# A change to a kernel

A Trainium2 kernel in raw Bass. Each change is traced through the code before it is run; then its result is given, and at the end why.

## The inputs

From the reference program:

~~~python
D_MODEL = 1024
BATCH = 1
SEQ = 512
DEPTH = 2
HEAD_DIM = 64
GROUP_HEADS = 4
GROUP_WIDTH = GROUP_HEADS * HEAD_DIM
N_GROUPS = 4
MIX_WIDTH = N_GROUPS * GROUP_WIDTH
BLOCK = 128
NEG_INF = -1e30
FOX_H = GROUP_HEADS
FOX_BIAS_INIT = 3.0
MLA_H = GROUP_HEADS
MLA_Q_RANK = D_MODEL // 4
MLA_KV_RANK = D_MODEL // 8
MLA_NOPE = HEAD_DIM
MLA_ROPE = HEAD_DIM // 2
MLA_V = HEAD_DIM
ROPE_THETA = 10000.0
SB_H = GROUP_HEADS
SWA_H = GROUP_HEADS
SWA_KV_H = 2
WINDOW = 128
D_FF = ((8 * D_MODEL + 767) // 768) * 256
ALPHA = (2.0 * DEPTH) ** 0.25
BETA = (8.0 * DEPTH) ** -0.25
SPLIT_SIZES = (
    FOX_H * HEAD_DIM, FOX_H * HEAD_DIM, FOX_H * HEAD_DIM, FOX_H,
    MLA_Q_RANK, MLA_KV_RANK, MLA_ROPE,
    SB_H * HEAD_DIM, SB_H * HEAD_DIM, SB_H * HEAD_DIM,
    SWA_H * HEAD_DIM, SWA_KV_H * HEAD_DIM, SWA_KV_H * HEAD_DIM,
)
IN_WIDTH = sum(SPLIT_SIZES)
MIX_WIDTH_2 = D_MODEL
DA_WIDTH = MIX_WIDTH_2 // 2
SC_WIDTH = MIX_WIDTH_2 // 4
DA_HEAD_DIM = 64
Q_BLOCK = 128
def setup_inputs(seed=0):
    out = dict(first_inputs(seed))
    for name, value in second_inputs(seed + 1).items():
        if name != "x":
            out[name + "_2"] = value
    return out
def setup_inputs(seed=0):
    import zlib
    import numpy as np
    out = dict(_drawn_inputs(seed))
    spreads = {}
    factors = {'fox_b_f': 26.392,
     'mla_g_q': 8.0,
     'mla_g_kv': 4.183,
     'swa_sinks': 3.68,
     'mix_g': 2.832,
     'ffn1_norm_2': 4.28,
     'lam_k1_2': 5.857,
     'lam_k2_2': 8.0,
     'subln_gain_2': 20.45,
     'lru_conv_b_2': 13.626,
     'lru_ba_2': 170.939,
     'lru_bx_2': 64.0,
     'ffn2_norm_2': 6.345,
     'final_norm_2': 21.102,
     'mix_norm_2': 3.077,
     'lru_wa_2': 3.109}
    for name, (base, spread) in spreads.items():
        noise = np.random.default_rng([zlib.crc32(name.encode()), seed]).standard_normal(out[name].shape)
        drawn = base * np.exp(spread * noise) if base else spread * noise
        out[name] = __import__('jax').numpy.asarray(drawn.astype(out[name].dtype))
    for name, factor in factors.items():
        out[name] = (out[name] * factor).astype(out[name].dtype)
    return out
~~~

## The kernel

This version passes the check below. Parts that the changes do not touch are left out, as marked.

~~~python
from contextlib import ExitStack, contextmanager
import math
import numpy as np
import concourse.bass as bass
from concourse import mybir
F32 = mybir.dt.float32
F32R = mybir.dt.float32r
ALU = mybir.AluOpType
ACT = mybir.ActivationFunctionType
AX = mybir.AxisListType
P = 128
D = 1024
S = 512
DEPTH = 2
HD = 64
DC = D // P
TT = S // P
FF = 2816
FC = FF // P
# ... lines 20 to 23 left out
SLOTS = 4
UNIT = 8 * P
# ... lines 26 to 40 left out
HALVES = (slice(0, S // 2), slice(S // 2, S))
LN_HALVED = dict(ln1=DC - 2, ln2=DC - 1)
LN_LAG = 3
LN_SOURCE = dict(ln1=("wo",), ln2=("ffn", "down"))
# ... lines 45 to 49 left out
def ln_cut(s):
    return slice(0, S) if s is None else HALVES[s]
# ... lines 52 to 57 left out
FILLERS = ((("sq", 0), 0, 3), (("sk", 0), 3, 6), (("sq", 1), 6, 8), (("sk", 1), 8, 10), (("sv", 0), 10, 12),
           (("sv", 1), 12, 14), (("sv", 2), 14, 16), (("sv", 3), 16, 18), ("wk", 18, 20), (("wq", 0), 20, 22),
# ... lines 60 to 66 left out
DIFF_ITEMS = [(h, i) for h in range(4) for i in range(TT)]
DIFF_LAG = 2
DIFF_FILLERS = ((("k2", 1), 0, 2), (("q2", 2), 2, 4), (("k2", 2), 4, 6), (("q2", 3), 6, 8), (("k2", 3), 8, 10),
                (("scb", 0), 10, 13), (("scb", 1), 13, 16))
OPEN_ENDS = 3
EARLY_CHUNKS = (6, 7, 4, 5)
def diff_filler_chunks(n):
    for key, begin, end in DIFF_FILLERS:
        if begin <= n < end:
            at = [DC * k // (end - begin) for k in range(end - begin + 1)]
            return key, range(at[n - begin], at[n - begin + 1])
    return None, ()
def diff_filler_ended(n):
    return next((key for key, _, end in DIFF_FILLERS if end == n), None)
# ... lines 81 to 92 left out
    for key, begin, end in FILLERS:
# ... lines 94 to 98 left out
    return next((key for key, _, end in FILLERS if end == n), None)
# ... lines 100 to 135 left out
class Signal:
    def __init__(self, counts, sem, name, credit=0):
        self.counts, self.sem, self.name, self.credit = counts, sem, name, credit
# ... lines 139 to 146 left out
        for key in mine:
# ... lines 148 to 155 left out
        if self.here(key) in known:
            return self.here(key)
        return key if key in known else next(k for k in ((layer, DEPTH - 1, key) for layer in LAYERS) if k in known)
    def done(self, key, n=1):
        key = self.here(key)
        assert key not in self.events, (self.name, key)
        self.total += n
        self.events[key] = [self.total, {}]
        self.open[-1].append(key)
        self.counts.found[self.name] = self.events
        return self.sem, n
    def number(self, key, rounds=None):
# ... lines 168 to 175 left out
    def after(self, key, rounds=None):
        return self.sem, self.number(key, rounds)
    def before(self, key):
        return self.sem, self.number(key) - self.credit
    def carried(self, first, again):
        if not self.counts.known:
            return self.sem, 1
        layer, l = self.counts.lap
        return self.sem, self.count((layer, l - 1, again)) if l else self.number(first)
# ... lines 185 to 190 left out
def build(nc, t, known):
    counts = Counts(known)
    loop = counts.loop
    with ExitStack() as ctx:
# ... lines 195 to 200 left out
        def signal(name, credit=0):
            s = Signal(counts, ctx.enter_context(nc.semaphore(name)), name, credit)
            counts.signals.append(s)
            return s
        resid = sb("resid", [P, DC, S])
        raw = sb("raw", [P, SLOTS, UNIT])
        w_hi = sb("w_hi", [P, SLOTS, UNIT], F32R)
        w_lo = sb("w_lo", [P, SLOTS, UNIT], F32R)
# ... lines 209 to 213 left out
        zero = sb("zero", [P, 2])
# ... lines 215 to 241 left out
        mix2, mix_hi, mix_lo_place, probs2, probs2_t, t5_hi, gate_i = overlay(
# ... lines 243 to 253 left out
        def mix_lo_of(c):
            return mix_lo_heads[:, c, :] if c < 3 else mix_lo_place[:, c, :]
# ... lines 256 to 259 left out
        sb("place_of_h", [P, 2 * FC * S])
# ... lines 261 to 278 left out
        raw_in = [signal(f"raw_in{u}") for u in range(SLOTS)]
        const_in = signal("const_in")
        rel_in = signal("rel_in")
        x_in = [signal(f"x_in{c}") for c in range(DC)]
        par_in = signal("par_in")
        par2_in = signal("par2_in")
        lru_in = signal("lru_in")
        t5_out = signal("t5_out")
        out_done = signal("out_done")
        fills = signal("fills")
# ... lines 289 to 294 stand in the diff
        a_read = signal("a_read", 2)
        s_read = signal("s_read", 4)
        x_hi = signal("x_hi")
        squared = signal("squared")
        rooted = signal("rooted")
        affine = signal("affine")
        gated = signal("gated")
        act_step = signal("act_step")
        first_hi = signal("first_hi")
        v_read = signal("v_read", 2)
        end_read = signal("end_read")
        x_lo = signal("x_lo")
        value = signal("value")
        centered = signal("centered")
        scaled = signal("scaled")
        factor_ready = signal("factor_ready")
        row_max = signal("row_max")
        probs_ready = signal("probs_ready")
        added = signal("added")
        product = signal("product")
        dve_step = signal("dve_step")
# ... lines 316 to 319 left out
        def end_kept(c):
            return (end_read if c < 2 else v_read).after(("wout", c))
        block = ctx.enter_context(nc.Block())
        @block.sync
        def _(sp):
            for kind, n in HEAD:
                if kind == "x":
                    sp.dma_start(resid[:, n, :], t["x"][:, n, :]).then_inc(*x_in[n].done("x", 16))
                else:
                    sp.dma_start(raw[:, n, :], t["w_stream"][0, n]).then_inc(*raw_in[n].done("head", 16))
            with loop(sp, "stream", UNITS // SLOTS - 1) as i:
                for u in range(SLOTS):
                    sp.wait_ge(*w_split.before(("unit", u)))
                    sp.dma_start(raw[:, u, :], t["w_stream"][i + 1, u]
                                 ).then_inc(*raw_in[u].done("unit", 16))
            for s, cut in enumerate(HALVES):
# ... lines 336 to 340 left out
        def _(pool):
            pool.sem_inc(w_split.sem, SLOTS)
            w_split.done("head", SLOTS)
            pool.memset(zero[:, :], 0.0).then_inc(*fills.done("zero"))
            pool.memset(eps_column[:, :], 1e-5).then_inc(*fills.done("eps"))
            pool.memset(ones[:, :], 1.0).then_inc(*fills.done("ones"))
            pool.wait_ge(*fills.after("ones"))
# ... lines 348 to 359 stand in the diff
                pe.wait_ge(*a_read.before(key))
                return bank_a[a_read.slot(key, 2)]
            def v_bank(key):
                pe.wait_ge(*v_read.before(key))
                return bank_v[v_read.slot(key, 2)]
            def s_banks(keys):
                pe.wait_ge(*s_read.before(keys[-1]))
                return [bank_s[s_read.slot(key, 4)] for key in keys]
            def unit(key):
                pe.wait_ge(w_split.sem, w_used.number(key))
                return w_used.slot(key, SLOTS)
            def mm3(out, lhs_hi, lhs_lo, rhs_hi, rhs_lo, first, last):
                pe.matmul(out, lhs_hi, rhs_hi, start=first, stop=False)
                pe.matmul(out, lhs_hi, rhs_lo, start=False, stop=False)
                return pe.matmul(out, lhs_lo, rhs_hi, start=False, stop=last)
            def w_tile(u, k, n=P):
                return w_hi[:, u, k * n:(k + 1) * n], w_lo[:, u, k * n:(k + 1) * n]
            def project(key, bank, wait=None, hi=xn_hi, lo=xn_lo, inside={}):
                u = unit(key)
                b = bank(key)
                for c in range(DC):
                    if wait:
                        pe.wait_ge(*wait(c))
# ... lines 383 to 388 stand in the diff
            def project_rows(tag, n_units, cols):
                per = DC // n_units
                banks = []
                for n in range(n_units):
                    u = unit((tag, "unit", n))
                    for tile in range(TT):
                        if n == 0:
                            banks.append((v_bank if tile % 2 else a_bank)((tag, tile)))
                        cut = slice(tile * P, (tile + 1) * P)
                        for k in range(per):
# ... lines 399 to 404 stand in the diff
            def token_sums(key, source, n=0, bank=stat_bank):
                for tile in range(TT):
                    mm = pe.matmul(bank[:, n + tile:n + tile + 1], source[:, tile * P:(tile + 1) * P],
                                   ones[:, 0:1], start=True, stop=True, skip_group_check=True)
                mm.then_inc(*sums.done(key))
            def to_rows(out, column, tiles=TT):
                for t in range(tiles):
                    ins = pe.transpose(out[:, t * P:(t + 1) * P], small[:, column + t:column + t + 1].to_broadcast([P, P]),
                                       ident[:, :])
                return ins
# ... lines 415 to 428 left out
            def ln_stats(tag, s):
# ... lines 430 to 436 left out
                for n, sources in enumerate((of_sums, of_squares)):
                    for _, ready in sources:
                        pe.wait_ge(*ready)
                    for t in range(2):
                        column = bank_s[0][:, 4 * s + 2 * n + t:4 * s + 2 * n + t + 1]
                        tile = slice((2 * s + t) * P, (2 * s + t + 1) * P)
                        for k, (source, _) in enumerate(sources):
# ... lines 444 to 446 left out
            def ln_spread(tag, s):
                for n, name in enumerate(("rstd", "offset")):
                    pe.wait_ge(*factor_ready.after((tag, name, s)))
                    to_rows(factor_banks(s)[n][:, HALVES[1]], 16 * s + 10 + 2 * n, 2).then_inc(*sums.done((tag, name, s)))
            def out_chunks(bank, c, ks):
                u = w_used.slot(("wo", c), SLOTS)
                for k in ks:
# ... lines 454 to 459 stand in the diff
                def chunks(c, ks):
                    return out_chunks(banks[c], c, ks)
                unit(("wo", 0))
                chunks(0, range(0, 4))
                early_sums("swa", added.after(("swa", "squares")), group_squares[:, 0, :])
                unit(("wo", 1))
                banks[1] = v_bank(("wo", 1))
# ... lines 467 to 471 left out
                for c in range(OPEN_OUTS):
                    chunks(c, range(6, 8)).then_inc(*w_used.done(("wo", c)))
                for c in range(OPEN_OUTS, DC - 2):
                    u = unit(("wo", c))
                    b = v_bank(("wo", c))
                    for k in range(DC):
# ... lines 478 to 483 stand in the diff
                    for c, u in zip((DC - 2, DC - 1), used):
                        b = v_bank(("wo", c, s))
                        for k in range(DC):
                            if s == 1 and c == DC - 2 and k == 4:
                                ln_stats(tag, 0)
# ... lines 489 to 494 stand in the diff
                for s, cut in enumerate(HALVES):
                    for n in range(DC + (len(pairs) - 1) * lag):
                        for p, pair in enumerate(pairs):
# ... lines 498 to 502 left out
                            for key, bank in pair:
                                if key not in units:
# ... lines 505 to 510 stand in the diff
                            stats()
                        if spread_factors and s == 0 and n == 7:
                            spread_factors()
            def final_sums(s, opened, closed):
                for tile in (2, 3, 0, 1):
                    column, rows = final_column(tile), slice(tile * P, (tile + 1) * P)
# ... lines 517 to 525 left out
            def down(tag, norm=None, done=1):
                for c in range(DC):
                    halves = HALVES if norm and c == DC - 1 else (slice(0, S),)
                    for s, cut in enumerate(halves):
                        key = (tag, "down", c, s) if len(halves) > 1 else (tag, "down", c)
                        b = v_bank(key)
                        for f in range(FC):
                            i = c * FC + f
                            if i % 8 == 0 and s == 0:
                                unit((tag, "wd", i // 8))
                            u = w_used.slot((tag, "wd", i // 8), SLOTS)
                            if c == 0 and f < 2 * done:
                                pe.wait_ge(*x_lo.after((tag, f"h{f // 2}", f % 2)))
# ... lines 539 to 544 stand in the diff
                                mm.then_inc(*sums.done(key))
                            if s == 1 and f == 3 and norm != "final":
                                ln_stats(norm, 0)
# ... lines 548 to 557 left out
            def ffn_rest(tag, done=1):
                with loop(pe, tag, FC // 2 - done):
# ... lines 560 to 610 left out
            def pair_values(tag, p):
# ... lines 612 to 616 left out
                if (tag, p) == ("stick", 0):
                    pe.wait_ge(*v_read.after(("sv", 3)))
# ... lines 619 to 648 left out
            def swa_scores(pair, i):
                lo, n, cut = max(i - 1, 0) * P, (i + 1) * P, slice(i * P, (i + 1) * P)
# ... lines 651 to 660 left out
            def sv_chunks(tile, chunks):
                first = w_used.slot(("sv", "unit", 0), SLOTS)
                assert first + 3 <= SLOTS
                rows_hi, rows_lo = (w[:, first:first + 3, :].rearrange("p s c -> p (s c)") for w in (w_hi, w_lo))
                cut = slice(tile * P, (tile + 1) * P)
                for c in chunks:
                    if tile == 0 and c in (0, 2, 5):
                        unit(("sv", "unit", (0, 2, 5).index(c)))
# ... lines 669 to 674 stand in the diff
                        mm.then_inc(*sums.done(("sv", tile)))
            def filler(n):
                key, chunks = filler_chunks(n)
# ... lines 678 to 681 left out
                if key[0] == "sv":
                    sv_chunks(key[1], chunks)
                    return
# ... lines 685 to 690 stand in the diff
                if g == EARLY_ROWS:
                    pe.wait_ge(*s_read.after(("swa", PAIRS["swa"][1][1], TT - 1)))
                b = v_bank(("mixrow", g)) if g < EARLY_ROWS else mix_row_bank(g)
# ... lines 694 to 709 left out
            def attention():
                scores = dict(fox=fox_scores, mla=mla_scores, stick=stick_scores, swa=swa_scores)
                for n in range(len(STREAM) + TURN_LAG + 1):
# ... lines 713 to 719 left out
                    if n == len(STREAM):
                        unit(("wo", 2))
# ... lines 722 to 737 left out
            def diff():
                def scores(item):
                    h, i = item
                    n, cut = (i + 1) * P, slice(i * P, (i + 1) * P)
                    lo = max(i - 1, 0) * P
                    banks = s_banks([("diff", h, i, m) for m in range(2)])
                    for m, b in enumerate(banks):
                        pe.matmul(b[:, 0:n], mix2[half(m), h, cut], da_k[half(m), h, 0:n], start=True, stop=True)
                    for m, b in enumerate(banks):
# ... lines 747 to 760 left out
                def filler(n):
# ... lines 762 to 764 left out
                    if 0 in chunks:
                        filler_bank[key] = v_bank(key)
# ... lines 767 to 772 stand in the diff
                def end_chunks(c, ks):
                    u = w_used.slot(("wout", c), SLOTS)
                    for k in ks:
# ... lines 776 to 781 stand in the diff
                    if c < 2:
                        pe.wait_ge(*s_read.after(("diff", 3, TT - 2, 1)))
                    banks[c] = early_end_bank(c) if c < 2 else v_bank(("wout", c))
# ... lines 785 to 822 left out
                end_chunks(2, EARLY_CHUNKS)
# ... lines 824 to 829 left out
                for c in range(OPEN_ENDS):
                    end_chunks(c, (3,)).then_inc(*w_used.done(("wout", c)))
                for c in range(OPEN_ENDS, DC):
                    u = unit(("wout", c))
# ... lines 834 to 841 stand in the diff
                project_halves(((kr, c0), (c1, fk0)) if l else ((kr,), (c0,), (c1,), (fk0,)),
                               lambda c, s: x_lo.carried(("in1", c, s), ("ln2", c, s)), LN_LAG if l else HEAD_LAG,
                               *(late_half("ln2", "layer1", l - 1) if l else ()))
# ... lines 845 to 856 left out
                u = unit("uq")
                for c in range(2):
                    pe.wait_ge(*x_lo.after(("lat", c)))
                for n in range(5):
                    b = v_bank(("uq", n))
                    rows = slice(0, 96 if n < 4 else P)
                    for c in range(2):
# ... lines 864 to 869 stand in the diff
                for h in range(4):
                    b = a_bank(("uk", h))
                    cols = slice(h * HD, h * HD + P)
                    mm3(b[:, :], w_hi[:, u, cols], w_lo[:, u, cols], lat_hi[:, 2, :], lat_lo[:, 2, :],
                        True, True).then_inc(*sums.done(("uk", h)))
                for n, tiles in enumerate(UV_TILES):
                    b = a_bank(("uv", n))
# ... lines 877 to 883 stand in the diff
                project_halves([[(("ffn", "gate0", k), a_bank), (("ffn", "up0", k), v_bank)] for k in range(2)],
                               lambda c, s: x_lo.after(("ln1", c, s)), LN_LAG, *late_half("ln1", "layer1", l))
                ffn_rest("ffn")
                down("ffn", "ln2")
            for l in counts.laps("layer2"):
# ... lines 889 to 898 left out
                pe.matmul(stat_bank[:, 8:10], ones[0:HD, :], small[0:HD, 64:66], start=True, stop=True,
# ... lines 900 to 903 left out
                for c in range(2):
                    pe.wait_ge(*lru_in.after("lru_w"))
                    pe.wait_ge(*dve_step.after(("xr", c)))
                    for m, name in enumerate("ri"):
# ... lines 908 to 927 left out
        def _(act):
# ... lines 929 to 1100 left out
            def attention():
                act.wait_ge(*w_used.after("ukv"))
                act.wait_ge(*x_lo.after(("lat", 2)))
                act.wait_ge(*v_read.after(("uq", 4)))
# ... lines 1105 to 1135 left out
            act.sem_inc(a_read.sem, 2)
            act.sem_inc(s_read.sem, 4)
            act.wait_ge(*fills.after("eps"))
            act.activation(small[:, 31:32], zero[:, 0:1], ACT.Copy).then_inc(*act_step.done("copy_table"))
# ... lines 1140 to 1144 left out
            for kind, n in HEAD:
# ... lines 1146 to 1148 left out
                else:
                    act.wait_ge(*raw_in[n].after("head"))
                    act.activation(w_hi[:, n, :], raw[:, n, :], ACT.Copy).then_inc(*first_hi.done(n))
# ... lines 1152 to 1158 left out
            for l in counts.laps("layer1"):
# ... lines 1160 to 1193 left out
                for h in range(4):
                    for r, part in ((0, 2), (64, 3)):
                        ins = act.activation(aug_q[r:r + 4, h, :], work[0:4, part, :], ACT.Copy, scale=ident[0:4, h:h + 1])
                ins.then_inc(*act_step.done("aug"))
# ... lines 1198 to 1201 left out
                for n, tiles in enumerate(UV_TILES):
                    k = len(tiles)
                    act.wait_ge(*(sums.after(("uv", n)) if n < 2 else w_used.after("ukv")))
# ... lines 1205 to 1312 left out
        def _(dve):
            def v_bank(key):
                return bank_v[v_read.slot(key, 2)]
            def step(ins, key):
                ins.then_inc(*dve_step.done(key))
# ... lines 1318 to 1322 left out
            def split_lo_half(tag, c, s):
                dve.wait_ge(*x_hi.after((tag, c, s)))
                dve.tensor_tensor(xn_lo[:, c, HALVES[s]], resid[:, c, HALVES[s]], xn_hi[:, c, HALVES[s]].bitcast(F32),
                                  ALU.subtract).then_inc(*x_lo.done((tag, c, s)))
            def inverse_root(tag, groups, n, eps, source=stat_bank):
                dve.tensor_scalar(small[:, 0:groups * TT], source[:, 0:groups * TT], 1.0 / n, eps,
                                  ALU.mult, ALU.add).then_inc(*dve_step.done((tag, "var")))
                inverse(tag, groups)
            def add_pair(key, a, b):
                dve.tensor_tensor(a, a, b, ALU.add).then_inc(*added.done(key))
# ... lines 1333 to 1349 left out
            def accumulate(tag, c, out, chunk, ready=None):
                if c:
# ... lines 1352 to 1355 left out
                    dve.tensor_tensor(out, chunk(0) if c == 1 else out, chunk(c), ALU.add).then_inc(*added.done((tag, c)))
# ... lines 1357 to 1374 left out
            def first_add(c, s):
# ... lines 1376 to 1378 left out
                dve.tensor_tensor(ln_sum[:, HALVES[s]], first_place(0, s) if c == 1 else ln_sum[:, HALVES[s]],
                                  first_place(c, s), ALU.add).then_inc(*added.done(("first", c, s)))
            def norm_ln(tag, ready, last=False):
                def out_bank(c, s):
                    return out_in_scores if (tag, c) == ("ln1", 2) else v_bank(ln_key(tag, c, s))
                def base(c):
                    dve.scalar_tensor_tensor(out=resid[:, c, :], in0=resid[:, c, :], scalar=ALPHA, in1=ln_shift[:, :],
                                             op0=ALU.mult, op1=ALU.add).then_inc(*dve_step.done((tag, "base", c)))
# ... lines 1387 to 1392 left out
                def add_sum(c, s):
# ... lines 1394 to 1397 left out
                    dve.tensor_tensor(ln_sum[:, cut], (resid[:, 2, :] if c == 3 else ln_sum[:, :])[:, cut],
                                      resid[:, c, cut], ALU.add).then_inc(*added.done(ln_key(tag, c, s, tag, "sum")))
# ... lines 1400 to 1424 left out
                def split_lo_gained(c, s):
                    dve.wait_ge(*x_hi.after((tag, c, s)))
                    dve.scalar_tensor_tensor(out=xn_lo[:, c, HALVES[s]], in0=resid[:, c, HALVES[s]],
                                             scalar=col(par2, C2, "ffn1", c), in1=xn_hi[:, c, HALVES[s]].bitcast(F32),
                                             op0=ALU.mult, op1=ALU.subtract).then_inc(*x_lo.done((tag, c, s)))
# ... lines 1430 to 1452 left out
                for c in range(2):
                    dve.wait_ge(*ready(c, None))
                    dve.scalar_tensor_tensor(out=resid[:, c, :], in0=resid[:, c, :], scalar=ALPHA, in1=out_bank(c, None)[:, :],
                                             op0=ALU.mult, op1=ALU.add).then_inc(*v_read.done(ln_key(tag, c, None)))
                dve.wait_ge(*v_read.after(ln_key(tag, 1, None)))
                dve.tensor_tensor(work[:, 3, :], resid[:, 0, :], resid[:, 1, :], ALU.add).then_inc(*added.done((tag, "first")))
# ... lines 1459 to 1462 left out
                for c in range(2):
                    dve.tensor_tensor(resid[:, c, :], resid[:, c, :], ln_shift[:, :], ALU.add).then_inc(*centered.done((tag, c)))
# ... lines 1465 to 1497 left out
            def hidden_lo(tag, k, at, h):
                dve.wait_ge(*x_hi.after((tag, h, k)))
                dve.tensor_tensor(h_lo[:, at, :], work[:, 2 + k:3 + k, :], h_hi[:, at, :].bitcast(F32),
                                  ALU.subtract).then_inc(*x_lo.done((tag, h, k)))
# ... lines 1502 to 1525 left out
            def down(tag, after_chunk):
                for c in range(DC):
                    key = (tag, "down", c)
                    dve.wait_ge(*down_ready(tag, c))
                    dve.scalar_tensor_tensor(out=resid[:, c, :], in0=v_bank(key)[:, :], scalar=0.5,
                                             in1=resid[:, c, :], op0=ALU.mult, op1=ALU.add).then_inc(*v_read.done(key))
                    after_chunk(c)
            def final_norm():
                def add_half(key, cut, ready):
                    dve.wait_ge(*ready)
                    dve.scalar_tensor_tensor(out=resid[:, key[2], cut], in0=v_bank(key)[:, cut], scalar=0.5,
                                             in1=resid[:, key[2], cut], op0=ALU.mult, op1=ALU.add).then_inc(*v_read.done(key))
# ... lines 1538 to 1540 left out
                for s, cut in enumerate(HALVES):
# ... lines 1542 to 1544 left out
                    for tile in (2 * s, 2 * s + 1):
                        ins = dve.tensor_scalar(small[:, tile:tile + 1], final_column(tile), 1.0 / D, 1e-6, ALU.mult, ALU.add)
                    ins.then_inc(*dve_step.done(("final", "var", s)))
# ... lines 1548 to 1593 left out
            def keep_filler(key):
                if key[0] == "sv":
                    tile = key[1]
                    dve.wait_ge(*(sums.after(key) if tile < TT - 1 else w_used.after(("sv", "unit", 2))))
# ... lines 1598 to 1645 left out
            def mix_apply_chunk(c):
# ... lines 1647 to 1652 left out
                ins = dve.scalar_tensor_tensor(out=work[:, c % 4, :], in0=qmix[:, c, :], scalar=col(par1, C1, "mix_g", c),
                                               in1=b[:, :], op0=ALU.mult, op1=ALU.mult)
                if c % 2 == 0:
                    ins.then_inc(*value.done(("mixnorm", c)))
                else:
                    ins.then_inc(*(v_read.done(("mixrow", g)) if g < EARLY_ROWS else scaled.done(("mixnorm", c))))
# ... lines 1659 to 1667 left out
            dve.sem_inc(v_read.sem, 2)
            for kind, n in HEAD:
                if kind == "x":
                    split_lo_half("in1", n, 0)
                else:
                    dve.wait_ge(*first_hi.after(n))
                    dve.tensor_tensor(w_lo[:, n, :], raw[:, n, :], w_hi[:, n, :].bitcast(F32), ALU.subtract
                                      ).then_inc(w_split.sem, 1)
# ... lines 1676 to 1692 left out
            for l in counts.laps("layer1"):
# ... lines 1694 to 1741 left out
                for r, part in ((0, 2), (64, 3)):
                    ins = dve.tensor_scalar(aug_k[r + 32:r + 36, :], work[0:4, part, :], -1.0, None, ALU.mult)
                ins.then_inc(*dve_step.done("aug"))
                for tile in (1, 3):
                    dve.wait_ge(*(sums.after(("fv", 1)) if tile == 1 else w_used.after(("fv", "unit", 1))))
# ... lines 1747 to 1755 left out
                dve.wait_ge(*w_used.after("uq"))
                b = v_bank(("uq", 4))
                for h in range(4):
                    r = slice(h * ROPE, (h + 1) * ROPE)
                    ins = dve.tensor_tensor(work[64:96, h, :], b[r, :], rope[r, 1, :], ALU.mult)
                ins.then_inc(*v_read.done(("uq", 4)))
                dve.wait_ge(*v_read.after(("uq", 4)))
# ... lines 1763 to 1784 left out
            for l in counts.laps("layer2"):
                ffn_scaled("ffn1", "rms1", 1 if l else 2)
                down("ffn1", lambda c: gained_lo("rms2", C2["mix"], c))
                for m, (q, k) in enumerate((("lq1", "lk1"), ("lq2", "lk2"))):
                    ins = dve.tensor_tensor(small[0:HD, 64 + m:65 + m], par2[0:HD, C2[q]:C2[q] + 1],
                                            par2[0:HD, C2[k]:C2[k] + 1], ALU.mult)
                ins.then_inc(*dve_step.done("lam_products"))
# ... lines 1792 to 1804 left out
                for c in range(2):
# ... lines 1806 to 1810 left out
                    for d in (1, 2, 3):
                        ins = dve.scalar_tensor_tensor(out=xr[:, c, d:S], in0=lru_x[:, c, 0:S - d], scalar=w(3 - d),
# ... lines 1813 to 1905 left out
                dve.tensor_tensor(t5_lo[:, :, :], t5, t5_hi[:, :, :].bitcast(F32), ALU.subtract).then_inc(*dve_step.done("t5_lo"))
                def keep_value_rows(tile):
                    dve.wait_ge(*(sums.after(("v2", 1)) if tile == 1 else w_used.after(("v2", "unit", 3))))
# ... lines 1909 to 1916 left out
                for n in range(len(heads) + 1):
# ... lines 1918 to 1926 left out
                    if 1 <= n <= len(heads):
# ... lines 1928 to 1935 left out
                        dve.scalar_tensor_tensor(out=probs2[:, slot, 0:w], in0=probs2[:, slot + 1, 0:w],
                                                 scalar=small[:, 97 + k:98 + k], in1=probs2[:, slot, 0:w],
                                                 op0=ALU.mult, op1=ALU.add).then_inc(*probs_ready.done(("diff", h, i)))
# ... lines 1939 to 1956 left out
                for c in range(DC + 1):
                    if c < DC:
                        dve.wait_ge(*w_used.after(("wout", c)))
                        b = early_end_bank(c) if c < 2 else v_bank(("wout", c))
                        dve.tensor_tensor(resid[:, c, :], resid[:, c, :], b[:, :], ALU.add
                                          ).then_inc(*(end_read if c < 2 else v_read).done(("wout", c)))
# ... lines 1963 to 1973 left out
def _proj_units(w):
    return [_cols_unit(w[:, c:c + P]) for c in range(0, w.shape[1], P)]
def _row_units(w):
    per = UNIT // w.shape[1]
    return [w[n * per * P:(n + 1) * per * P].reshape(per, P, -1).transpose(1, 0, 2).reshape(P, UNIT)
            for n in range(DC // per)]
def _ffn_units(gate, up, down):
    out = []
    for g, u in zip(_proj_units(gate), _proj_units(up)):
        out += [g, u]
    tiles = down.reshape(FC, P, DC, P).transpose(1, 2, 0, 3).reshape(P, FC, UNIT)
    return out + [tiles[:, n] for n in range(FC)]
def _columns(v):
    return v.reshape(-1, P).T
def _units(a):
# ... lines 1989 to 1991 left out
    for l in range(DEPTH):
        w = a["w_in"][l]
        cut = dict(zip("fq fk fv fg cq ckv kr sq sk sv wq wk wv".split(), np.split(
# ... lines 1995 to 1999 left out
        wq = cut["wq"].reshape(D, 4, HD)[:, pairs].reshape(D, 256)
        out.append(_cols_unit(first))
        c, fk = _proj_units(np.concatenate([cut["cq"], cut["ckv"]], 1)), _proj_units(cut["fk"])
        out += [c[0], c[1], fk[0], c[2]] + _proj_units(cut["fq"]) + [fk[1]]
        out += _row_units(cut["fv"])
        uq = a["mla_w_uq"][l]
# ... lines 2006 to 2012 stand in the diff
        rows = np.concatenate([cut["sv"], cut["wv"]], 1).reshape(DC, P, 384).transpose(1, 0, 2)
        out += list(rows.reshape(P, 3, UNIT).transpose(1, 0, 2)) + _proj_units(cut["wk"]) + _proj_units(wq)
        wo = a["w_o"][l].copy()
        wo[768:] = wo[768:].reshape(4, HD, D)[pairs].reshape(256, D)
        out += _proj_units(wo) + _ffn_units(a["w_gate"][l], a["w_up"][l], a["w_down"][l])
    for l in range(DEPTH):
        q, k, v, b, c, x, lx, lg = np.split(a["w_in_2"][l], [512, 1024, 1536, 1792, 2048, 2304, 2560], axis=1)
        out += _ffn_units(a["ffn1_gate_2"][l], a["ffn1_up_2"][l], a["ffn1_down_2"][l])
        for w in (lg, lx, c, x):
            out += _proj_units(w)
        q, k = _proj_units(q), _proj_units(k)
        out += [q[0], k[0]] + _row_units(v)
        out += [q[1], k[1], q[2], k[2], q[3], k[3]] + _proj_units(b)
        out += _proj_units(a["w_out_2"][l])
        out += _ffn_units(a["ffn2_gate_2"][l], a["ffn2_up_2"][l], a["ffn2_down_2"][l])
    assert len(out) == UNITS
    return np.stack(out).reshape(UNITS // SLOTS, SLOTS, P, UNIT)
def _parameters(a):
    pairs = [0, 2, 1, 3]
# ... lines 2032 to 2034 left out
    for l in range(DEPTH):
# ... lines 2036 to 2039 left out
        mix_g[768:] = mix_g[768:].reshape(4, HD)[pairs].reshape(256)
# ... lines 2041 to 2050 left out
        put(par2, C2["ba"], a["lru_ba_2"][l].reshape(-1))
        put(par2, C2["bx"], a["lru_bx_2"][l].reshape(-1))
        put(par2, C2["sc_w"], a["sc_conv_w_2"][l].reshape(-1))
        put(par2, C2["lru_w"], a["lru_conv_w_2"][l].reshape(-1))
        put(par2, C2["final"], a["final_norm_2"])
        for name in ("q1", "k1", "q2", "k2"):
            par2[l, 0:HD, C2["l" + name]] = a[f"lam_{name}_2"][l]
# ... lines 2058 to 2060 left out
        for m, name in enumerate(("lru_wa_2", "lru_wx_2")):
# ... lines 2062 to 2102 left out
def kernel(**inputs):
    from concourse import bacc
    from concourse.bass_utils import run_bass_kernel_spmd
    ins = arrays(inputs)
# ... lines 2107 to 2115 left out
~~~

## The check

Each version is built for the chip and then run in the instruction-level simulator with its race detector on. The run must end, and the outputs must be finite and agree with the reference within bounds. A version can fail by a data race, a semaphore race, a deadlock, NaN or inf, wrong values, a read of memory that it has not written, or a refusal by the build. The simulator fills memory that was never written with NaN and refuses most reads of bytes that still belong to an earlier tile.

## Change 1, to the kernel above

~~~diff
--- before.py
+++ after.py
@@ -289,6 +289,7 @@
         hi_split = signal("hi_split")
         w_split = signal("w_split", SLOTS)
         w_used = signal("w_used", SLOTS)
+        half_used = signal("half_used", SLOTS)
         sums = signal("sums")
         scores_ready = signal("scores_ready")
         turned = signal("turned")
@@ -348,12 +349,13 @@
             with loop(pool, "stream", UNITS // SLOTS - 1):
                 for u in range(SLOTS):
                     pool.wait_ge(*raw_in[u].after("unit"))
-                    pool.wait_ge(w_used.sem, w_split.before(("unit", u))[1])
-                    pool.tensor_tensor(zero[:, 1:2], zero[:, 0:1], zero[:, 0:1], ALU.add)
-                    pool.tensor_copy(w_hi[:, u, :], raw[:, u, :]).then_inc(*hi_split.done(("unit", u)))
-                    pool.wait_ge(*hi_split.after(("unit", u)))
-                    pool.tensor_tensor(w_lo[:, u, :], raw[:, u, :], w_hi[:, u, :].bitcast(F32),
-                                       ALU.subtract).then_inc(*w_split.done(("unit", u)))
+                    for n, (left, cut) in enumerate(((half_used, slice(0, UNIT // 2)), (w_used, slice(UNIT // 2, UNIT)))):
+                        pool.wait_ge(left.sem, w_split.before(("unit", u))[1])
+                        pool.tensor_tensor(zero[:, 1:2], zero[:, 0:1], zero[:, 0:1], ALU.add)
+                        pool.tensor_copy(w_hi[:, u, cut], raw[:, u, cut]).then_inc(*hi_split.done(("unit", u, n)))
+                        pool.wait_ge(*hi_split.after(("unit", u, n)))
+                        ins = pool.tensor_tensor(w_lo[:, u, cut], raw[:, u, cut], w_hi[:, u, cut].bitcast(F32), ALU.subtract)
+                    ins.then_inc(*w_split.done(("unit", u)))
         @block.tensor
         def _(pe):
             def a_bank(key):
@@ -383,6 +385,8 @@
                     if c in inside:
                         inside[c]()
                     mm = mm3(b[:, :], *w_tile(u, c), hi[:, c, :], lo[:, c, :], c == 0, c == DC - 1)
+                    if c == DC // 2 - 1:
+                        mm.then_inc(*half_used.done(key))
                 mm.then_inc(*w_used.done(key))
             def is_split(tag):
                 return lambda c: x_lo.after((tag, c))
@@ -399,6 +403,8 @@
                             c = n * per + k
                             mm = mm3(banks[tile][:, 0:cols], xn_hi[:, c, cut], xn_lo[:, c, cut],
                                      *w_tile(u, k, cols), c == 0, c == DC - 1)
+                            if tile == TT - 1 and k == per // 2 - 1:
+                                mm.then_inc(*half_used.done((tag, "unit", n)))
                         if n == n_units - 1 and tile < TT - 1:
                             mm.then_inc(*sums.done((tag, tile)))
                     mm.then_inc(*w_used.done((tag, "unit", n)))
@@ -454,6 +460,8 @@
                     if c == 0 or k < OUTS_IN_STREAM:
                         pe.wait_ge(*x_lo.after(("mixnorm", k)))
                     mm = mm3(bank[:, :], *w_tile(u, k), xn_hi[:, k, :], xn_lo[:, k, :], k == 0, k == DC - 1)
+                    if k == DC // 2 - 1:
+                        mm.then_inc(*half_used.done(("wo", c)))
                 return mm
             def project_out(tag):
                 banks = [v_bank(("wo", 0)), None, out_in_scores]
@@ -478,6 +486,8 @@
                         if c == OPEN_OUTS and k == 4:
                             ln_shift_sum(tag)
                         mm = mm3(b[:, :], *w_tile(u, k), xn_hi[:, k, :], xn_lo[:, k, :], k == 0, k == DC - 1)
+                        if k == DC // 2 - 1:
+                            mm.then_inc(*half_used.done(("wo", c)))
                     mm.then_inc(*w_used.done(("wo", c)))
                 used = [unit(("wo", c)) for c in (DC - 2, DC - 1)]
                 for s, cut in enumerate(HALVES):
@@ -489,6 +499,8 @@
                             if s == 1 and c == DC - 1 and k == 1:
                                 ln_spread(tag, 0)
                             mm = mm3(b[:, cut], *w_tile(u, k), xn_hi[:, k, cut], xn_lo[:, k, cut], k == 0, k == DC - 1)
+                            if s == 1 and k == DC // 2 - 1:
+                                mm.then_inc(*half_used.done(("wo", c)))
                         mm.then_inc(*(w_used.done(("wo", c)) if s else sums.done(("wo", c, s))))
             def project_halves(pairs, wait, lag, stats=None, spread_factors=None):
                 units, banks = {}, {}
@@ -505,6 +517,8 @@
                                     units[key], banks[key] = unit(key), bank(key)
                                 mm = mm3(banks[key][:, cut], *w_tile(units[key], c), xn_hi[:, c, cut], xn_lo[:, c, cut],
                                          c == 0, c == DC - 1)
+                                if s == 1 and c == DC // 2 - 1:
+                                    mm.then_inc(*half_used.done(key))
                                 if s == 1 and c == DC - 1:
                                     mm.then_inc(*w_used.done(key))
                         if stats and s == 0 and n == 4:
@@ -539,6 +553,8 @@
                             elif c == 0:
                                 pe.wait_ge(*x_lo.after((tag, "h", f % 2), f // 2 - done))
                             mm = mm3(b[:, cut], *w_tile(u, i % 8), h_hi[:, f, cut], h_lo[:, f, cut], f == 0, f == FC - 1)
+                            if s == len(halves) - 1 and (i % 8 == 3 and f < FC - 1 or i % 8 == 4 and f == 0):
+                                mm.then_inc(*half_used.done((tag, "wd", i // 8)))
                             if i % 8 == 7 and s == len(halves) - 1:
                                 mm.then_inc(*w_used.done((tag, "wd", i // 8)))
                             elif f == FC - 1:
@@ -669,6 +685,8 @@
                     cols = slice(c * 384, (c + 1) * 384)
                     mm = mm3(filler_bank[("sv", tile)][:, 0:384], xn_hi[:, c, cut], xn_lo[:, c, cut],
                              rows_hi[:, cols], rows_lo[:, cols], c == 0, c == DC - 1)
+                    if tile == TT - 1 and c in (1, 3, 6):
+                        mm.then_inc(*half_used.done(("sv", "unit", (1, 3, 6).index(c))))
                     if tile == TT - 1 and c in (2, 5, 7):
                         mm.then_inc(*w_used.done(("sv", "unit", (2, 5, 7).index(c))))
                     elif c == DC - 1:
@@ -685,6 +703,8 @@
                 u = unit(key) if 0 in chunks else w_used.slot(key, SLOTS)
                 for c in chunks:
                     mm = mm3(filler_bank[key][:, :], *w_tile(u, c), xn_hi[:, c, :], xn_lo[:, c, :], c == 0, c == DC - 1)
+                    if c == DC // 2 - 1:
+                        mm.then_inc(*half_used.done(key))
                 if DC - 1 in chunks:
                     mm.then_inc(*w_used.done(key))
             def mix_row(g):
@@ -767,6 +787,8 @@
                     u = unit(key) if 0 in chunks else w_used.slot(key, SLOTS)
                     for c in chunks:
                         mm = mm3(filler_bank[key][:, :], *w_tile(u, c), xn_hi[:, c, :], xn_lo[:, c, :], c == 0, c == DC - 1)
+                        if c == DC // 2 - 1:
+                            mm.then_inc(*half_used.done(key))
                     if DC - 1 in chunks:
                         mm.then_inc(*w_used.done(key))
                 banks = {}
@@ -776,6 +798,8 @@
                         if c == 0:
                             pe.wait_ge(*x_lo.after(("subln", k)))
                         mm = mm3(banks[c][:, :], *w_tile(u, k), mix_hi[:, k, :], mix_lo_of(k), k == EARLY_CHUNKS[0], k == 3)
+                        if k == 2:
+                            mm.then_inc(*half_used.done(("wout", c)))
                     return mm
                 def open_end(c):
                     unit(("wout", c))
@@ -834,8 +858,11 @@
                     b = v_bank(("wout", c))
                     for k in range(DC):
                         mm = mm3(b[:, :], *w_tile(u, k), mix_hi[:, k, :], mix_lo_of(k), k == 0, k == DC - 1)
+                        if k == DC // 2 - 1:
+                            mm.then_inc(*half_used.done(("wout", c)))
                     mm.then_inc(*w_used.done(("wout", c)))
             pe.sem_inc(w_used.sem, SLOTS)
+            pe.sem_inc(half_used.sem, SLOTS)
             pe.wait_ge(*fills.after("ones"))
             for l in counts.laps("layer1"):
                 kr, c0, c1, fk0 = ("kr", v_bank), (("c", 0), a_bank), (("c", 1), a_bank), (("fk", 0), v_bank)
@@ -864,6 +891,8 @@
                         cols = slice(c * S + n * 96, c * S + n * 96 + rows.stop)
                         mm = mm3(b[rows, :], w_hi[:, u, cols], w_lo[:, u, cols], lat_hi[:, c, :], lat_lo[:, c, :],
                                  c == 0, c == 1)
+                        if n == 4 and c == 0:
+                            mm.then_inc(*half_used.done("uq"))
                     mm.then_inc(*(sums.done(("uq", n)) if n < 4 else w_used.done("uq")))
                 u = unit("ukv")
                 pe.wait_ge(*x_lo.after(("lat", 2)))
@@ -877,7 +906,9 @@
                     for k, tile in enumerate(tiles):
                         cut = slice(tile * P, (tile + 1) * P)
                         mm = mm3(b[:, k * 256:(k + 1) * 256], lat_hi[:, 2, cut], lat_lo[:, 2, cut],
-                                 w_hi[:, u, 256:512], w_lo[:, u, 256:512], True, True)
+                                 w_hi[:, u, 512:768], w_lo[:, u, 512:768], True, True)
+                        if n == 0 and k == 0:
+                            mm.then_inc(*half_used.done("ukv"))
                     mm.then_inc(*(sums.done(("uv", n)) if n < 2 else w_used.done("ukv")))
                 attention()
                 project_out("ln1")
@@ -2006,7 +2037,7 @@
         turned = uq.reshape(256, 4, 96)[:, :, 64:][:, :, half_of].reshape(256, P)
         out.append(np.concatenate([uq, turned], 1).reshape(2, P, S).transpose(1, 0, 2).reshape(P, UNIT))
         ukv = np.zeros((P, UNIT), np.float32)
-        ukv[:, 0:512] = a["mla_w_ukv"][l].reshape(P, 4, 2, HD).transpose(0, 2, 1, 3).reshape(P, 512)
+        ukv.reshape(P, 2, 512)[:, :, 0:256] = a["mla_w_ukv"][l].reshape(P, 4, 2, HD).transpose(0, 2, 1, 3).reshape(P, 2, 256)
         out.append(ukv)
         sq, sk = _proj_units(cut["sq"]), _proj_units(cut["sk"])
         out += [sq[0], sk[0], sq[1], sk[1]]
~~~

### Trace

1. Hunks in order.
 - New semaphore `half_used`, credit `SLOTS`.
 - GpSimd: the split of a unit into `w_hi`/`w_lo` slot `u` becomes two halves, columns 0:512 after `half_used` and 512:1024 after `w_used`. `w_split` is incremented after the second.
 - `project`, `project_rows`, `out_chunks`, the two `wo` loops, `project_halves`, `down`, `sv_chunks`, both fillers, `end_chunks`, the later `wout` loop, `uq` and `ukv` each gain one `half_used.done` per unit.
 - `pe.sem_inc(half_used.sem, SLOTS)`.
 - `uv` reads columns 512:768 instead of 256:512, and the host layout of `ukv` moves with it.

2. What must hold on the GpSimd side. The wait is `pool.wait_ge(left.sem, w_split.before(("unit", u))[1])`, the same number for both semaphores. Both start at 4. The m-th unit of the whole stream (m above 4) waits for value m, which means that m-4 units have been released. So unit q+4 rewrites columns 0:512 of unit q's slot once `half_used` has q counted increments. Each `half_used` increment must therefore come in unit order and after the last read of columns 0:512 of its unit. `UNIT` is 1024, so with 128-column tiles the first half is k = 0, 1, 2, 3.

3. The two halves on GpSimd. `hi_split` now counts two per unit under distinct keys `("unit", u, n)`, and the subtract waits for its own copy. `w_split` rises only on the second subtract. Could the first subtract still be unfinished when PE starts? Each Q7 core handles its own 16 partitions in instruction sequence, and completion is counted over all cores, so a core's second share follows its first. No fault is found here.

4. `project`: k runs 0..7 in order and the increment is on c = 3, the last tile of the first half. The Trainium skill's TensorE page states that matmuls start and complete in program order, so that completion covers c = 0..2. `w_used` is on c = 7, another instruction.

5. `project_rows`: `fv` has 2 units, so per = 4 and 256 columns each. k = 1 ends at column 512. `v2` has 4 units, so per = 2 and 512 columns, and k = 0 ends at 512. The increment is taken at tile 3, after tiles 0..2 have read the unit. Right.

6. `project_halves`: the increment is at s = 1, c = 3. Keys of one pair increment in unit order, and a later pair lags. Its increments follow the earlier pair's. Right for both forms of `pairs`.

7. `down`, FC = 22, i = 22c + f. An ordinary unit increments at i%8 = 3. Where f = 21 meets i%8 = 3 (c = 1, i = 43; c = 5, i = 131) the instruction already carries `sums`, so the increment moves to i = 44 and i = 132, where f = 0 and i%8 = 4. Does that count one per unit? f = 0 with i%8 = 4 needs 22c = 4 mod 8, so c = 2 and 6 only: exactly those two. In the halved last chunk the increment waits for s = 1. 22 units give 22 increments.

8. `sv_chunks`: chunks are 384 wide over three units. Unit 0's first half (0:512) ends in chunk 1 (384:768); unit 1's (1024:1536) ends with chunk 3 (1152:1536); unit 2's (2048:2560) ends in chunk 6 (2304:2688). The tuple (1, 3, 6) matches, at the last tile.

9. `wo`: chunk k = 3 is last of the first half in `out_chunks`, whose printed calls ascend: `range(0, 4)`, then `range(6, 8)` at the end. Some calls between are left out. The last two units increment at s = 1, k = 3, with c = 6 before c = 7.

10. `uq`: c = 0 reads columns n*96 up to 512 and c = 1 starts at 512. The last c = 0 read is n = 4, which increments. `ukv`: the `uk` reads end at 192 + 128 = 320 and stand before `uv`, and `uv` now reads 512:768, which the host fills from the second half of `reshape(P, 2, 512)`. Whether `uv` n = 0 has one tile, so that its matmul also gets `sums`, rests on `UV_TILES`, which is left out.

11. `end_chunks`, c = 0, 1, 2 of `wout`. The order is not ascending: `EARLY_CHUNKS` is (6, 7, 4, 5), `start` is `k == EARLY_CHUNKS[0]`, `stop` is `k == 3`. The last call is `end_chunks(c, (3,)).then_inc(*w_used.done(("wout", c)))`. So k = 3 comes after k = 2 for each of the three. The increment is `if k == 2: mm.then_inc(*half_used.done(("wout", c)))`. Yet k = 3 reads `w_tile(u, 3)`, columns 384:512, which lie inside 0:512. Is the slot rewritten in that window?

12. Let `wout` 0 be unit q. Its successor in the slot is unit q+4, `wout` 4, since w_out gives eight consecutive units. `raw` for it was refetched once unit q had been split. GpSimd reaches it after unit q+3's second half, which needs unit q-1 in `w_used`; q-1 is the last filler unit, `scb` 1, finished before. Its own first-half wait is then met by the k = 2 increment of `wout` 0. Then `tensor_copy(w_hi[:, u, 0:512], ...)` and the subtract into `w_lo` run.

13. PE meanwhile has still to wait for `x_lo.after(("subln", 3))` at c = 0 and then read `w_hi`/`w_lo[:, u, 384:512]` of that slot. No printed wait holds GpSimd until this read; `w_used` of `wout` 0 guards only the second half. The left-out lines of this section cannot put k = 3 earlier, since the printed `w_used` call does it. The same window recurs for c = 1 and 2 and in each layer.

14. The later `wout` loop (c from 3) ascends and increments at k = 3. Right.

15. Ranking: the first met fault is the unordered pair in steps 11 to 13: GpSimd's write and the matmul's read of columns 384:512. If the copy runs first, the product would also take `wout` 4's weights, but the race is met before any output is compared. A hang is not indicated, as one increment per unit is kept. The forecast is a data race.

Verdict before the run: it fails with a data race (chance of passing: 4 in 100).

### Result

The version failed with a data race.

~~~text
RaceCondition: Single-core race (core 0)
READ(w_hi) without proper synchronization with prior op WRITE(w_hi) which is Pool instruction #1760, but this READ is only synchronized with Pool instructions through #1751.
Prior Instruction I-147 :  PL TensorCopy out=[dt.float32r@w_hi_set:[[4096, 128], [1, 512]]] in=[dt.float32@raw_set:[[4096, 128], [1, 512]]]  update:S[hi_split]++1
Current Instruction I-7943 :  PE Matmult wait:S[x_lo]>=184 out=[dt.float32@bank_s0_set:[[512, 128], [1, 512]]] in=[dt.float32r@mix_hi_set+1536:[[4096, 128], [1, 512]], dt.float32r@w_hi_set+384:[[4096, 128], [1, 128]]] start_tensor_calc=False stop_tensor_calc=False tile_size=(128, 128) tile_position=(0, 0) 
~~~

## Trying a fix

Steps 11 to 13 found this fault. The PE read at `mix_hi_set+1536` and `w_hi_set+384` is k = 3 of `wout` 0, waiting on `x_lo` in `bank_s0`; Pool #1760, an I-147 `TensorCopy` of 512 columns, is the early rewrite. The release needs an instruction after every k = 3 read.

~~~diff
--- before.py
+++ after.py
@@ -799,6 +799,4 @@
                             pe.wait_ge(*x_lo.after(("subln", k)))
                         mm = mm3(banks[c][:, :], *w_tile(u, k), mix_hi[:, k, :], mix_lo_of(k), k == EARLY_CHUNKS[0], k == 3)
-                        if k == 2:
-                            mm.then_inc(*half_used.done(("wout", c)))
                     return mm
                 def open_end(c):
@@ -859,5 +857,7 @@
                     for k in range(DC):
                         mm = mm3(b[:, :], *w_tile(u, k), mix_hi[:, k, :], mix_lo_of(k), k == 0, k == DC - 1)
-                        if k == DC // 2 - 1:
+                        if c == OPEN_ENDS and k < OPEN_ENDS:
+                            mm.then_inc(*half_used.done(("wout", k)))
+                        elif k == DC // 2 - 1:
                             mm.then_inc(*half_used.done(("wout", c)))
                     mm.then_inc(*w_used.done(("wout", c)))
~~~

The `wout` 3 matmuls at k = 0, 1, 2 now release the first halves of `wout` 0, 1, 2, after all their reads; k = 3 releases its own. Unit order and one increment per unit remain, and no instruction gains a second increment. `wout` 3 needs only the release of `scb` 1, so no waiting cycle appears. A slip in the second feed-forward block or a later lap could still be hidden, but its printed loops were checked. Chance of passing: 88 in 100.

The patched version passed the check.

The run confirms that the race is gone and that no second fault shows; the patched version was not run on a chip. The patch cures the fault: each release now follows its k = 3 read.

It gives up the early release for `wout` 0, 1 and 2, whose first halves now come free even after `w_used`, later than needed. "needs only the release of `scb` 1" is too narrow: `b = v_bank(("wout", c))` also waits on `v_read`. Part of the code that raises `v_read` is left out, so that no waiting cycle passes through it is shown by the run, not by the printed lines.

## Why change 1 failed

The rule comes from the code: a release must ride on or after the last read of what it frees, in the order in which PE issues the reads, unless another wait holds the writer back until that read.

In the kernel before the change the whole slot waited for `w_used`, on k = 3. A chip could be harmed (not run): the Trainium skill's overview says engines run in parallel and synchronise only through semaphores, and k = 3 could read another unit's weights.

The trace in hindsight. The forecast was right. Step 11 decided it: the release at k = 2 precedes the read of tile 3. Steps 12 and 13 supplied the overtaking writer and the absent wait.

Recounted: 22c + 21 gives i = 43 and 131, with 44 and 132 next; the `sv` tuple (1, 3, 6) and the `uk` end at 320 hold.

Step 10 left `UV_TILES` open, and step 9 the left-out `out_chunks` calls; the patched version keeps both pieces of code, and the simulator accepted them. Step 2 rested on the left-out body of `number`.

To carry over. When a buffer's release is split into parts, check at every consumer that the increment sits on or after the last read of that part in issue order, especially where chunks are visited out of column order, as with `EARLY_CHUNKS`.
